# A change to a kernel

A Trainium2 kernel in Tile for eight cores. Each change is traced through the code before it is run; then its result is given, and at the end why.

## The inputs

From the reference program:

~~~python
D_MODEL = 1024
BATCH = 1
SEQ = 512
DEPTH = 2
DEC_BATCH = 1
DEC_SEQ = 256
PAST_LEN = 128
GRID_W = 64
HEAD_DIM = 64
D_FF = 2752
NORM_EPS = 1e-6
ROPE_THETA = 10000.0
Q_BLOCK = 128
NA_HEADS = 8
NA_WIN_ROWS = 8
NA_WIN_COLS = 16
MLA_HEADS = 8
MLA_Q_RANK = 384
MLA_KV_RANK = 256
MLA_NOPE_DIM = 64
MLA_ROPE_DIM = 32
MLA_V_DIM = 64
GQA_HEADS = 16
GQA_KV_HEADS = 4
N_EVEN = (DEPTH + 1) // 2
N_ODD = DEPTH // 2
NA_WIDTH = NA_HEADS * HEAD_DIM
AB_IN_WIDTH = 3 * NA_WIDTH + MLA_Q_RANK + MLA_KV_RANK + MLA_ROPE_DIM
AB_OUT_WIDTH = NA_WIDTH + MLA_HEADS * MLA_V_DIM
C_OUT_WIDTH = GQA_HEADS * HEAD_DIM
C_IN_WIDTH = C_OUT_WIDTH + 2 * GQA_KV_HEADS * HEAD_DIM
kernel_name = "hybrid_grid_encoder_na_mla_gqa"
_drawn_inputs = setup_float32
def setup_float32(seed: int = 0) -> dict:
    key = jax.random.key(0)
    ks = jax.random.split(key, 24)
    def dense(k, shape, fan_in):
        return jax.random.normal(k, shape, jnp.float32) * (fan_in ** -0.5)
    def gain(k, shape):
        return 1.0 + 0.02 * jax.random.normal(k, shape, jnp.float32)
    return {
        "x_prompt": jax.random.normal(ks[0], (BATCH, SEQ, D_MODEL), jnp.float32),
        "x_sample": jax.random.normal(ks[1], (DEC_BATCH, DEC_SEQ, D_MODEL), jnp.float32),
        "norm_ffn1": gain(ks[2], (DEPTH, D_MODEL)),
        "ffn1_wg": dense(ks[3], (DEPTH, D_MODEL, D_FF), D_MODEL),
        "ffn1_wu": dense(ks[4], (DEPTH, D_MODEL, D_FF), D_MODEL),
        "ffn1_wd": dense(ks[5], (DEPTH, D_FF, D_MODEL), D_FF),
        "norm_mix": gain(ks[6], (DEPTH, D_MODEL)),
        "ab_w_in": dense(ks[7], (N_EVEN, D_MODEL, AB_IN_WIDTH), D_MODEL),
        "ab_na_bias": 0.02 * jax.random.normal(ks[8], (N_EVEN, NA_HEADS, 2 * NA_WIN_ROWS - 1, 2 * NA_WIN_COLS - 1), jnp.float32),
        "ab_q_norm": gain(ks[9], (N_EVEN, MLA_Q_RANK)),
        "ab_w_uq": dense(ks[10], (N_EVEN, MLA_Q_RANK, MLA_HEADS * (MLA_NOPE_DIM + MLA_ROPE_DIM)), MLA_Q_RANK),
        "ab_kv_norm": gain(ks[11], (N_EVEN, MLA_KV_RANK)),
        "ab_w_ukv": dense(ks[12], (N_EVEN, MLA_KV_RANK, MLA_HEADS * (MLA_NOPE_DIM + MLA_V_DIM)), MLA_KV_RANK),
        "ab_w_out": dense(ks[13], (N_EVEN, AB_OUT_WIDTH, D_MODEL), AB_OUT_WIDTH),
        "c_w_in": dense(ks[14], (N_ODD, D_MODEL, C_IN_WIDTH), D_MODEL),
        "c_q_norm": gain(ks[15], (N_ODD, HEAD_DIM)),
        "c_k_norm": gain(ks[16], (N_ODD, HEAD_DIM)),
        "c_w_out": dense(ks[17], (N_ODD, C_OUT_WIDTH, D_MODEL), C_OUT_WIDTH),
        "norm_ffn2": gain(ks[18], (DEPTH, D_MODEL)),
        "ffn2_wg": dense(ks[19], (DEPTH, D_MODEL, D_FF), D_MODEL),
        "ffn2_wu": dense(ks[20], (DEPTH, D_MODEL, D_FF), D_MODEL),
        "ffn2_wd": dense(ks[21], (DEPTH, D_FF, D_MODEL), D_FF),
        "final_norm": gain(ks[22], (D_MODEL,)),
    }
def setup_float32(seed=0):
    import zlib
    import numpy as np
    out = dict(_drawn_inputs(seed))
    spreads = {}
    factors = {'norm_ffn1': 4.479,
     'norm_mix': 8.0,
     'ab_na_bias': 8.0,
     'ab_q_norm': 8.0,
     'ab_kv_norm': 8.0,
     'c_q_norm': 8.0,
     'c_k_norm': 8.0,
     'norm_ffn2': 5.111,
     'final_norm': 2.825}
    for name, (base, spread) in spreads.items():
        noise = np.random.default_rng([zlib.crc32(name.encode()), seed]).standard_normal(out[name].shape)
        drawn = base * np.exp(spread * noise) if base else spread * noise
        out[name] = __import__('jax').numpy.asarray(drawn.astype(out[name].dtype))
    for name, factor in factors.items():
        out[name] = (out[name] * factor).astype(out[name].dtype)
    return out
def setup_inputs():
    return {k: jnp.asarray(v).astype(jnp.bfloat16) for k, v in setup_float32(0).items()}
~~~

## The kernel

This version passes the check below. Parts that the changes do not touch are left out, as marked.

~~~python
import numpy as np
import ml_dtypes
import concourse.bass as bass
from concourse import mybir
BF = mybir.dt.bfloat16
F32 = mybir.dt.float32
HF = mybir.dt.float16
RF = mybir.dt.float32r
I32 = mybir.dt.int32
ALU = mybir.AluOpType
ACTF = mybir.ActivationFunctionType
AX = mybir.AxisListType
EPS = 1e-6
KT = 8
DFF = 344
FT = [(0, 128), (128, 128), (256, 88)]
ORD = (2, 0, 1)
# ... lines 18 to 85 left out
class Tasks:
    LAT = {"P": 0.12, "D": 0.14, "A": 0.2, "X": 0.7, "Z": 0.0}
    def __init__(self, slots):
        self.now = 0.0
        self.tasks = []
        self.ev = {}
        self.engine = {e: 0.0 for e in self.LAT}
        self.free = {t: [0.0] * n for t, n in slots.items()}
        self.n = 0
    def spawn(self, prio, gen):
        self.n += 1
        self.tasks.append([prio, self.n, gen, self.now, ("Z", 0.0)])
    def sig(self, name, lat=0.0):
        self.ev[name] = self.now + lat
    def rel(self, tag, lat=0.0):
        self.free[tag].append(self.now + lat)
# ... lines 102 to 113 left out
    def run(self):
        while self.tasks:
            best = None
            for t in self.tasks:
                st = self._start(t)
# ... lines 119 to 121 left out
            now, t = best[0][0], best[1]
# ... lines 123 to 126 left out
            elif w[0] == "alt":
                d, back = min((max(t[3], self.engine[e]) + d, e) for e, d in w[1:])
                self.engine[back] = d
                now = d + self.LAT[back]
            elif not (isinstance(w, tuple) and w[0] == "w"):
                for e, d in [w] if isinstance(w, tuple) else w:
                    if e == "Z":
                        now += d
                    else:
                        now = max(now, self.engine[e]) + d
# ... lines 137 to 142 stand in the diff
                self.tasks.remove(t)
def _na_mask():
    m = np.zeros((128, 2, 40), np.float32)
    for b in range(2):
        for j in range(32):
            col = 32 * b + j
            st = min(max(col - 8, 0), 48)
            for u in range(40):
                k = 24 * b + u
                if not (st <= k < st + 16):
                    m[j::32, b, u] = NEG
    return m
def kernel(tc, ins, outs):
# ... lines 156 to 169 left out
    tpad = nc.dram_tensor("na_pad", [32, 15, 144], BF)
    from contextlib import ExitStack
    ET = mybir.EngineType
    with ExitStack() as es:
        W = es.enter_context(tc.tile_pool(name="w", bufs=1))
        WK = es.enter_context(tc.tile_pool(name="wk", bufs=2))
# ... lines 176 to 182 stand in the diff
        nc.sync.dma_start(out=x_nat[64:96, :], in_=ins["x_sample"][0])
        ident = W.tile([128, 128], BF, name="ident")
        nc.sync.dma_start(out=ident[:], in_=t_ident[:])
        g1_nat = W.tile([16, 128], BF, name="g1_nat")
        nc.scalar.dma_start(out=g1_nat[:], in_=ins["norm_ffn1"].rearrange("l (k p) -> (l k) p", p=128))
        wg, wu, wd = {}, {}, {}
        def ffn_views(i, l):
            wt = W.tile([128, 2 * KT * DFF + 3072], BF, name=f"wt{i}{l}", tag="wt", bufs=3)
            key = (i, l)
            wg[key] = wt[:, 0:KT * DFF].rearrange("p (k f) -> p k f", k=KT)
            wu[key] = wt[:, KT * DFF:2 * KT * DFF].rearrange("p (k f) -> p k f", k=KT)
            v = wt[:, 2 * KT * DFF:].rearrange("p (t d) -> p t d", t=3)
            wd[key] = [v[:, t] for t in range(3)]
            return v
        def load_gu(i, l, nm, dst, gate=None):
# ... lines 198 to 205 left out
        wsg = WK.tile([128, KT, DFF], BF, name="wsg", tag="rv0", bufs=1)
        wsu = WK.tile([128, KT, DFF], BF, name="wsu", tag="rv1", bufs=1)
        wsd = WK.tile([128, 3, 1024], BF, name="wsd", tag="rv2", bufs=1)
# ... lines 209 to 213 left out
        wg[1, 0], wu[1, 0] = (t[:, 0:KT * DFF].rearrange("p (k f) -> p k f", k=KT) for t in wr)
        wd[1, 0] = [wr[0][:, KT * DFF:], wr[1][:, KT * DFF:], wr2[:]]
# ... lines 216 to 222 left out
        for i, nm in enumerate(("c_q_norm", "c_k_norm")):
# ... lines 224 to 228 left out
        ones = W.tile([128, 128], BF, name="ones")
# ... lines 230 to 245 left out
        g_bias = W.tile([128, 2, 12, 40], BF, name="g_bias")
# ... lines 247 to 252 left out
        v_ml = [W.tile([128, 4, 128], HF, name="v_mlp"), W.tile([128, 2, 128], HF, name="v_mls")]
        v_g = []
        kvw = [[W.tile([128, 8, 40], F32, name=f"kvw{b}", tag=f"kvw{b}") for b in range(2)],
               [W.tile([128, 4, 40], F32, name=f"kvws{b}", tag=f"kvws{b}") for b in range(2)]]
        k_ml = [W.tile([128, 512], F32, name="k_mlp", tag="kq0"), W.tile([128, 256], F32, name="k_mls", tag="kq1")]
        k_g = []
        nc.vector.memset(b_sb[:], 0.0)
        for t in v_na[0] + v_na[1]:
            nc.vector.memset(t[:, :, 64:128], 0.0)
        for t in v_ml:
# ... lines 263 to 269 stand in the diff
        xT = [xa[:, c] for c in range(3)]
# ... lines 271 to 294 stand in the diff
        def t_load_mix0():
            yield ("w", ("H", 0, ORD[2]))
            nc.vector.tensor_copy(out=w_c[0:1, 0, 0:1], in_=H[ORD[2]][0][0][0:1, 0, 0:1].bitcast(F32))
# ... lines 298 to 324 left out
            nc.scalar.copy(out=w_uqa[:, :, 96:128], in_=w_uq[:, :, 64:96])
            for o in (64, 96):
                nc.vector.tensor_scalar(out=w_uqb[:, :, o:o + 16], in0=w_uq[:, :, 80:96], scalar1=-1.0, scalar2=None, op0=ALU.mult)
                nc.scalar.copy(out=w_uqb[:, :, o + 16:o + 32], in_=w_uq[:, :, 64:80])
            sig("w0", 0.5)
            yield ("A", 1.4)
            nc.scalar.copy(out=w_na[:], in_=wsn[:])
            sig("wn")
            yield ("X", 5.5)
            yield ("D", 1.14)
            for b in range(2):
# ... lines 336 to 342 stand in the diff
            nc.tensor.transpose(gp2[:], g_nat[:], ident[0:63, 0:63])
            nc.vector.tensor_copy(out=gT[:], in_=gp2[:])
            rel("sm")
            nc.vector.tensor_scalar(out=gT[:, 56:59], in0=gT[:, 56:59], scalar1=float((384 / 1024) ** 0.5 * 96 ** -0.5), scalar2=None, op0=ALU.mult)
            nc.vector.tensor_scalar(out=gT[:, 59:61], in0=gT[:, 59:61], scalar1=float((256 / 1024) ** 0.5), scalar2=None, op0=ALU.mult)
            nc.vector.tensor_scalar(out=gT[:, 61:62], in0=gT[:, 61:62], scalar1=0.125, scalar2=None, op0=ALU.mult)
        def t_load_rest():
            def gate(st, c):
                g = gates[st, c]
                return g.bitcast(F32) if st == 1 else g
            yield ("w", ("H", 1, ORD[2]))
# ... lines 354 to 375 left out
            qz.append(W.tile([128, 2, 512], HF, name="qzp", tag="kq0"))
            qz.append(W.tile([128, 2, 256], HF, name="qzs", tag="kq1"))
            v_g.append(W.tile([128, 4, 2, 128], HF, name="v_gp", tag="vp"))
            v_g.append(W.tile([128, 2, 2, 128], HF, name="v_gs", tag="vs"))
            k_g.append(W.tile([128, 512], HF, name="k_gp", tag="kvw0"))
            k_g.append(W.tile([128, 256], HF, name="k_gs", tag="kvws0"))
# ... lines 382 to 431 left out
        gtab, qz, gates = [], [], {}
        H, C, oTs = [None] * 3, [None] * 3, {}
        def exchange(c, out, in_, rearrange=None, repeat=None, nm=""):
            print("VT", nm + str(c).strip("c"), T.now)
            with tc.collective(replica_groups=GROUPS, shared_outs=[out[:]], sems=1, stream=f"s{c}") as cc:
                inc = cc.remote_dma_broadcast_einops(out[:], in_[:], remote_sem=cc.sems[0], rearrange=rearrange, repeat=repeat)
                cc.wait_inc(cc.sems[0], inc, acquire=[out[:]])
        def rsqrt(y, x, sfx, steps=2):
            t = WK.tile(list(x.shape), F32, name="nt" + sfx, bufs=1)
            yield ("D", 0.1)
            nc.vector.tensor_scalar(out=y.bitcast(I32), in0=x.bitcast(I32), scalar1=-0.5, scalar2=float(0x5F3759DF), op0=ALU.mult, op1=ALU.add)
            for _ in range(steps):
                yield ("D", 0.1)
                nc.vector.tensor_tensor(out=t[:], in0=y, in1=y, op=ALU.mult)
                yield ("D", 0.1)
                nc.vector.scalar_tensor_tensor(out=t[:], in0=x, scalar=-0.5, in1=t[:], op0=ALU.mult, op1=ALU.mult)
                yield ("D", 0.1)
                nc.vector.scalar_tensor_tensor(out=y, in0=t[:], scalar=1.5, in1=y, op0=ALU.add, op1=ALU.mult)
        MM = 0.131
        def copy(eng, out, in_):
            if eng == "A":
                nc.scalar.copy(out=out, in_=in_)
            else:
                nc.vector.tensor_copy(out=out, in_=in_)
        def mm_k(out, w_of, Hk):
            n, m = len(Hk), len(Hk[0])
            for k in range(n):
                if k * m % 8 == 0:
                    yield ("P", min(8, (n - k) * m) * MM)
                for i in range(m):
                    nc.tensor.matmul(out, lhsT=w_of(k), rhs=Hk[k][i], start=(k == 0 and i == 0), stop=(k == n - 1 and i == m - 1))
# ... lines 463 to 468 stand in the diff
            nc.vector.tensor_tensor(out=xg[:], in0=x, in1=G_NORM[st].unsqueeze(2).to_broadcast([128, 8, 32]), op=ALU.mult)
            done.append(xg)
            sig(("xg", st, c))
        def norm_steps(st, c):
            x = xT[c]
            yield ("A", 0.31)
            sq = WK.tile([128, 8, 32], BF, name=f"sq{c}", bufs=1)
            nc.scalar.activation(out=sq[:], in_=x, func=ACTF.Square)
            T.now -= 0.5
            done = []
            spawn(-100, t_xg(st, x, done, c))
            T.now += 0.5
            yield ("acq", "sm")
            yield ("P", 0.22)
            ss = PS.tile([128, 32], F32, name="ss", tag="sm")
            for k in range(KT):
                nc.tensor.matmul(ss[:], lhsT=ones[:], rhs=sq[:, k, :], start=(k == 0), stop=(k == KT - 1))
            yield ("D", 0.1)
            rs = WK.tile([128, 32], F32, name=f"rs{c}", bufs=1)
            xe = WK.tile([128, 32], F32, name=f"xe{c}", bufs=1)
            nc.vector.tensor_scalar(out=xe[:], in0=ss[:], scalar1=EPS, scalar2=None, op0=ALU.add)
            rel("sm")
            yield from rsqrt(rs[:], xe[:], f"n{c}")
            yield ("w", ("xg", st, c))
            xg = done[0]
            yield from gather_steps(st, c, xg, rs[:])
            rel("xg")
        def gather_steps(st, c, xg, rs):
            split = st < 2
            rb = rs.unsqueeze(1).to_broadcast([128, 8, 32])
            yield ("D", 0.34)
            dt = RF if split else HF
            h = WK.tile([128, 8, 32], dt, name=f"h{c}", tag=f"h{c}", bufs=1)
            nc.vector.tensor_tensor(out=h[:], in0=xg[:], in1=rb, op=ALU.mult)
            if st == 6:
                yield from finish(c, h)
                return
# ... lines 506 to 511 stand in the diff
            yield ("X", 2.92 if split else 1.46)
            if st >= 1:
                gates[st, c] = Hn[0:1, 0, 0, 0:1]
            sig(("H", st, c))
        def t_post(st, c, send, scale):
            dt = send.dtype
            yield ("Z", 0.35)
            recv = WK.tile([128, 8, 256], dt, name=f"rv{c}", tag=f"rv{c}", bufs=1)
            exchange(c, recv, send.rearrange("p r k j -> p r (k j)"), rearrange="R p S f -> S p R f", nm="rv")
            yield ("X", 1.46 if dt == HF else 2.92)
            x = xT[c].rearrange("p k j -> p (k j)")
            if dt == HF:
# ... lines 524 to 529 left out
                nc.vector.scalar_tensor_tensor(out=x, in0=acc[:], scalar=scale, in1=x, op0=ALU.mult, op1=ALU.add)
                rel("sm")
            else:
                yield ("D", 1.14)
                nc.vector.tensor_tensor(out=recv[:, 0:4, :], in0=recv[:, 0:4, :], in1=recv[:, 4:8, :], op=ALU.add)
                yield ("D", 0.6)
                nc.vector.tensor_tensor(out=recv[:, 0:2, :], in0=recv[:, 0:2, :], in1=recv[:, 2:4, :], op=ALU.add)
                yield ("D", 0.34)
                nc.vector.tensor_tensor(out=recv[:, 0, :], in0=recv[:, 0, :], in1=recv[:, 1, :], op=ALU.add)
                yield ("D", 0.34)
# ... lines 540 to 555 stand in the diff
            yield ("X", 1.46)
            if c < 2:
                dst = outs[0][0].rearrange("(r c p) d -> c p r d", r=8, c=2)[c]
            else:
                dst = outs[1][0].rearrange("(r p) d -> p r d", r=8)
# ... lines 561 to 569 stand in the diff
                        nc.tensor.matmul(ps[:, e, :], lhsT=w_of(t, dt), rhs=rhs_of(t), start=(t == 0), stop=(t == nk - 1))
                eng = yield ("alt", ("A", 0.48), ("D", 0.6))
# ... lines 572 to 578 stand in the diff
            nc.scalar.activation(out=th[0:fn, :], in_=ps[0:fn, 0, :], func=ACTF.Tanh, scale=0.5)
            yield ("D", 0.34)
            ga = WK.tile([128, 256], F32, name="ga", bufs=2)
# ... lines 582 to 588 stand in the diff
            yield ("w", ("H", st, c))
            yield ("acq", "fg")
# ... lines 591 to 598 stand in the diff
            rel("fg")
            yield ("w", ("act", id(act)))
            send = WK.tile([128, 8, 8, 32], F32 if st == 0 else HF, name=f"send{c}", tag=f"H{c}", bufs=1)
            yield from down(lambda t, dt: wd[key][t][0:FT[t][1], dt * 128:(dt + 1) * 128], lambda t: act[0:FT[t][1], t, :], 3, send)
            rel("act")
            T.ev.pop(("act", id(act)))
            spawn(-100, t_post(st, c, send, 0.25))
        def t_out_proj(st, c, w):
            for a in range(2):
                yield ("w", ("o", st, c, a))
            send = WK.tile([128, 8, 8, 32], HF, name=f"send{c}", tag=f"H{c}", bufs=1)
            yield from down(lambda t, dt: w[:, dt * 128:(dt + 1) * 128], lambda t: oTs[st, c][:], 1, send)
            spawn(-100, t_post(st, c, send, 1.0))
# ... lines 612 to 644 stand in the diff
            hl = WK.tile([128, 2, 8, 32], HF, name="hl", bufs=2)
            nc.scalar.copy(out=hl[:, 0], in_=h[:])
# ... lines 647 to 655 stand in the diff
                        nc.tensor.matmul(pl[:, m], lhsT=w_c[:, k, m * 128:(m + 1) * 128], rhs=hl[:, i, k, :], start=(k + i == 0), stop=(k + i == KT))
            yield ("A", 0.23)
            sq = WK.tile([128, 5, 32], F32, name="sqc", bufs=2)
            nc.scalar.activation(out=sq[:], in_=pl[:, 0:5, :], func=ACTF.Square)
            yield ("A", 0.12)
            cT = WK.tile([128, 11, 32], HF, name=f"cT{c}", bufs=1)
            nc.scalar.copy(out=cT[:, 5, :], in_=pl[:, 5, :])
# ... lines 663 to 669 stand in the diff
            for g, (a, b) in enumerate(((0, 3), (3, 5))):
                for m in range(a, b):
                    nc.tensor.matmul(ss[:, g, :], lhsT=ones_f[:], rhs=sq[:, m, :], start=(m == a), stop=(m == b - 1))
# ... lines 673 to 675 left out
            nc.vector.tensor_scalar(out=xe[:, 0, :], in0=ss[:, 0, :], scalar1=EPS * 384 / 1024, scalar2=None, op0=ALU.add)
            nc.vector.tensor_scalar(out=xe[:, 1, :], in0=ss[:, 1, :], scalar1=EPS * 256 / 1024, scalar2=None, op0=ALU.add)
            rel("sm")
            yield from rsqrt(rs[:], xe[:], f"c{c}")
# ... lines 680 to 691 left out
        q0 = {}
        def q0_tile(c):
            if c not in q0:
                if c < 2:
                    qa = WK.tile([128, 2, 256], F32, name="qna", tag="grs", bufs=1)
                    qb = WK.tile([128, 2, 256], F32, name="qml", tag="gxe", bufs=1)
                    q0[0], q0[1] = (qa[:, 0], qb[:, 0]), (qa[:, 1], qb[:, 1])
                    nc.vector.memset(qa[64:128], 0.0)
                else:
                    qa = WK.tile([128, 2, 256], F32, name="qs", tag="gk", bufs=1)
                    q0[2] = (qa[:, 0], qa[:, 1])
                    nc.vector.memset(qa[64:128, 0], 0.0)
            return q0[c]
        def t_na_proj(c):
# ... lines 706 to 713 stand in the diff
            if c < 2:
                cp = [(q[0:64], None), (kvw[0][c][:, :, 8 * c:8 * c + 32], kv),
                      (kvw[0][1][:, :, 0:8], kv[:, :, 24:32]) if c == 0 else (kvw[0][0][:, :, 32:40], kv[:, :, 0:8])]
            else:
                kv = ps[:, 1, :].rearrange("p (r u) -> p r u", r=4)
                cp = [(q[0:64].rearrange("p (b r j) -> p b r j", b=2, r=4), None)] + [(kvw[1][b][:], kv[:, :, 24 * b:24 * b + 40]) for b in range(2)]
            for o, i in cp:
                eng = yield ("alt", ("A", 0.28), ("D", 0.3))
                if i is not None:
                    copy(eng, o, i)
                    continue
                i = ps[0:64, 0, :] if c < 2 else ps[0:64, 0, :].rearrange("p (r b j) -> p b r j", b=2, r=4)
                if eng == "A":
# ... lines 727 to 756 stand in the diff
            t1 = WK.tile([128, 256], F32, name="mt1", tag="th", bufs=2)
# ... lines 758 to 817 stand in the diff
            for t in range(kt):
                nc.tensor.matmul(o[:], lhsT=v_na[s][b][:, t, :], rhs=PTn[0:80, t, :], start=(t == 0), stop=False)
            for t in range(nm // 128):
                nc.tensor.matmul(o[:], lhsT=v_ml[s][:, t, :], rhs=PTm[:, t, :], start=False, stop=(t == nm // 128 - 1))
            rel("PT")
            rel("PT")
            eng = yield ("alt", ("A", 0.2), ("D", 0.2))
            if s == 0:
# ... lines 826 to 833 stand in the diff
            s, o = (0, c * 256) if c < 2 else (1, 0)
            yield ("w", ("H", 4, c))
# ... lines 836 to 843 stand in the diff
            sq = WK.tile([128, 2, 256], BF, name="gsq", bufs=2)
            nc.scalar.activation(out=sq[:], in_=ps[:], func=ACTF.Square)
            yield ("D", 0.6)
            y2 = WK.tile([128, 2, 256], HF, name="gy2", bufs=2)
            nc.vector.tensor_tensor(out=y2[:], in0=ps[:], in1=stab[:, :, c, :], op=ALU.mult)
            yield ("D", 0.6)
            y1 = WK.tile([128, 2, 256], HF, name="gy1", bufs=2)
            nc.vector.tensor_tensor(out=y1[:], in0=ps[:], in1=ctab[:, :, c, :], op=ALU.mult)
# ... lines 852 to 858 stand in the diff
            ss = PS.tile([128, 2, 2, 2], F32, name="gss", tag="sm")
            for i in range(2):
                for a in range(2):
                    nc.tensor.matmul(ss[:, i, a, :], lhsT=sq[:, i, a * 128:a * 128 + 128], rhs=ind_m[:], start=True, stop=True)
            yield ("D", 0.1)
            rs = rsq[c] = WK.tile([128, 2, 2, 2], F32, name=f"gr{c}", bufs=1)
# ... lines 865 to 873 stand in the diff
                eng = yield ("alt", ("A", 0.27), ("D", 0.33))
                copy(eng, qz[s][64 * u:64 * u + 64, u, o:o + 256], rot[64 * u:64 * u + 64, 0, :])
            yield from rsqrt(rs[:], xe[:], f"g{c}")
            yield ("D", 0.4)
            dg = WK.tile([128, 2, 128], F32, name="gdg", bufs=2)
            for a in range(2):
                nc.vector.tensor_scalar(out=dg[:, a], in0=ident_f[:], scalar1=rs[:, 1, a, 0:1], scalar2=1024.0, op0=ALU.mult, op1=ALU.mult)
# ... lines 881 to 887 stand in the diff
            nc.tensor.matmul(bc[:], lhsT=ones_f[:], rhs=dg[:].rearrange("p a b -> p (a b)"), start=True, stop=True)
            for h in (0, 64):
                yield ("D", 0.34)
                nc.vector.tensor_tensor(out=k_g[s][h:h + 64, o:o + 256], in0=kr[:], in1=bc[0:64, :], op=ALU.mult)
            rel("sm")
            rel("gq")
# ... lines 894 to 956 stand in the diff
        for i, c in enumerate(ORD):
            for st, key in ((0, (1, 0)), (2, (2, 0)), (3, (1, 1)), (5, (2, 1))):
                spawn(st * 10 + i, t_ffn(st, c, key))
            spawn(10 + i, t_na_proj(c))
            spawn(10 + i, t_mla_proj(c))
            spawn(40 + i, t_gqa_proj(c))
            for a in range(2):
                spawn(13 + i, t_ab_attn(c, a))
                spawn(43 + i, t_gqa_attn(c, a))
            spawn(8 + i, t_out_proj(1, c, w_abo))
            spawn(38 + i, t_out_proj(4, c, w_co))
# ... lines 968 to 971 left out
~~~

## The check

Each version is built for the chip and then run in the instruction-level simulator with its race detector on. The run must end, and the outputs must be finite and agree with the reference within bounds. A version can fail by a data race, a semaphore race, a deadlock, NaN or inf, wrong values, a read of memory that it has not written, or a refusal by the build. The simulator fills memory that was never written with NaN and refuses most reads of bytes that still belong to an earlier tile. Tile gives a tile its slot at its first write; tiles of one tag take their slots in the order in which the code first writes them, while other ready work may be reordered; a deadlock over slots is found when the kernel is built.

## Change 1, to the kernel above

~~~diff
--- before.py
+++ after.py
@@ -137,6 +137,7 @@
                         self.engine[e] = now
                         now += self.LAT[e]
             self.now = t[3] = now
+            self.prio = t[0]
             try:
                 t[4] = t[2].send(back)
             except StopIteration:
@@ -176,7 +177,7 @@
         PS = es.enter_context(tc.tile_pool(name="ps", bufs=2, space=bass.MemoryType.PSUM))
         es.enter_context(tc.manual_schedule(engines={ET.PE, ET.Activation, ET.DVE, ET.SP}))
         pid = nc.sync.partition_id()
-        T = Tasks({"gu": 2, "dn": 2, "s": 2, "sm": 2, "act": 2, "xg": 3, "P": 3, "PT": 4, "att": 3, "gq": 2, "fg": 1})
+        T = Tasks({"b": 6, "sm": 2, "act": 2, "xg": 3, "P": 4, "PT": 6, "att": 4, "pair": 3, "gq": 2, "fg": 1})
         sig, rel, spawn = T.sig, T.rel, T.spawn
         x_nat = WK.tile([96, 1024], BF, name="x_nat", tag="H1", bufs=1)
         nc.sync.dma_start(out=x_nat[0:64, :], in_=ins["x_prompt"][0])
@@ -263,7 +264,7 @@
             nc.vector.memset(t[:, :, 0:64], 0.0)
         nc.vector.memset(w_uqb[:, :, 0:64], 0.0)
         nc.vector.memset(w_c[:, :, 640:704], 0.0)
-        xps = PS.tile([128, 8, 96], BF, name="xps", tag="gu")
+        xps = PS.tile([128, 8, 96], BF, name="xps", tag="b", bufs=6)
         for k in range(KT):
             nc.tensor.transpose(xps[:, k, :], x_nat[:, k * 128:(k + 1) * 128], ident[0:96, 0:96])
         xa = W.tile([128, 3, 8, 32], F32, name="xa")
@@ -271,24 +272,8 @@
         gps = PS.tile([128, 16], BF, name="gps", tag="sm")
         nc.tensor.transpose(gps[:], g1_nat[:], ident[0:16, 0:16])
         gT1 = W.tile([128, 16], F32, name="gT1")
-        nc.vector.tensor_copy(out=xa[:], in_=xps[:].rearrange("p k (c j) -> p c k j", c=3))
-        nc.vector.tensor_copy(out=gT1[:], in_=gps[:])
-        sqa = WK.tile([128, 8, 3, 32], BF, name="sqa", tag="th", bufs=2)
-        nc.scalar.activation(out=sqa[:].rearrange("p k c j -> p c k j"), in_=xa[:], func=ACTF.Square)
-        ssa = PS.tile([128, 96], F32, name="ssa", tag="sm")
-        for k in range(KT):
-            nc.tensor.matmul(ssa[:], lhsT=ones[:], rhs=sqa[:, k].rearrange("p c j -> p (c j)"), start=(k == 0), stop=(k == KT - 1))
-        rsa = W.tile([128, 96], F32, name="rsa")
-        xea = WK.tile([128, 96], F32, name="xea", tag="xe0", bufs=1)
-        nc.vector.tensor_scalar(out=xea[:], in0=ssa[:], scalar1=EPS, scalar2=None, op0=ALU.add)
-        nc.scalar.copy(out=wg[1, 0], in_=wsg[:])
-        nc.scalar.copy(out=wu[1, 0], in_=wsu[:])
-        for t, fn in enumerate((128, 128, 88)):
-            nc.scalar.copy(out=wd[1, 0][t][0:fn], in_=wsd[0:fn, t])
         ident_h = W.tile([128, 128], HF, name="ident_h")
-        nc.scalar.copy(out=ident_h[:], in_=ident[:])
         ident_f = W.tile([128, 128], F32, name="ident_f")
-        nc.scalar.copy(out=ident_f[:], in_=ident[:])
         gT = W.tile([128, 63], F32, name="gT")
         G_NORM = [gT1[:, 0:8], gT[:, 16:24], gT[:, 32:40], gT[:, 8:16], gT[:, 24:32], gT[:, 40:48], gT[:, 48:56]]
         w_ab = ins["ab_w_in"][0].rearrange("(k p) f -> p k f", p=128)
@@ -336,7 +321,7 @@
                 nc.vector.tensor_tensor(out=g_bias[:, b], in0=g_raw[:, b], in1=mask_t[:, b].unsqueeze(1).to_broadcast([128, 12, 40]), op=ALU.add)
             sig("bias")
         def t_gains():
-            yield ("Z", 14.0)
+            yield ("Z", 13.0)
             yield ("acq", "sm")
             yield [("P", 0.05), ("D", 0.4)]
             gp2 = PS.tile([128, 63], BF, name="gp2", tag="sm")
@@ -463,6 +448,8 @@
         def r8(ap):
             return ap.rearrange("p (r j) -> p r j", r=8)
         def t_xg(st, x, done, c):
+            if st == 0:
+                yield ("w", "g1")
             yield ("acq", "xg")
             yield ("D", 0.34)
             xg = WK.tile([128, 8, 32], F32, name="xg", bufs=3)
@@ -506,6 +493,15 @@
             if st == 1:
                 spawn(-50, t_mla_own(c, h))
             yield ("Z", 0.35)
+            if st == 0 and c == ORD[0]:
+                Hs = WK.tile([128, 2, 8, 4, 32], dt, name=f"H{c}", tag=f"H{c}", bufs=1)
+                for i in range(2):
+                    exchange(c if i == 0 else "x", Hs[:, i].rearrange("p r k j -> p r (k j)"), h[:, 4 * i:4 * i + 4].rearrange("p k j -> p (k j)"), repeat="R p f -> S p R f", nm="H")
+                H[c] = [[Hs[:, k // 4, :, k % 4, :]] for k in range(KT)]
+                yield ("X", 1.46)
+                sig(("H", st, c))
+                yield ("X", 1.46)
+                return
             Hn = WK.tile([128, 8, 8, 32], dt, name=f"H{c}", tag=f"H{c}", bufs=1)
             exchange(c, Hn.rearrange("p r k j -> p r (k j)"), h.rearrange("p k j -> p (k j)"), repeat="R p f -> S p R f", nm="H")
             H[c] = [[Hn[:, :, k, :]] for k in range(KT)]
@@ -540,16 +536,16 @@
                 nc.vector.scalar_tensor_tensor(out=x, in0=recv[:, 0, :], scalar=scale, in1=x, op0=ALU.mult, op1=ALU.add)
             yield from norm_steps(st + 1, c)
         def finish(c, h):
-            yield ("acq", "s")
+            yield ("acq", "b")
             yield ("P", 0.8)
-            pp = PS.tile([32, 8, 128], HF, name="py", tag="s")
+            pp = PS.tile([32, 8, 128], HF, name="py", tag="b", bufs=6)
             for k in range(KT):
                 nc.tensor.transpose(pp[:, k, :], h[:, k, :], ident_h[:])
             yield ("D", 0.6)
             yn = WK.tile([32, 1024], BF, name=f"yn{c}", tag=f"H{c}", bufs=1)
             nc.vector.tensor_copy(out=yn[:, 0:512].rearrange("p (k d) -> p k d", k=4), in_=pp[:, 0:4])
             nc.scalar.copy(out=yn[:, 512:1024].rearrange("p (k d) -> p k d", k=4), in_=pp[:, 4:8])
-            rel("s", 0.1)
+            rel("b", 0.1)
             yield ("Z", 0.35)
             Y = W.tile([32, 8, 1024], BF, name=f"Y{c}", tag="wt", bufs=3)
             exchange(c, Y, yn, repeat="R p f -> S p R f", nm="Y")
@@ -561,9 +557,9 @@
             nc.sync.dma_start(out=dst, in_=Y[:])
         def down(w_of, rhs_of, nk, send):
             for d2 in range(4):
-                yield ("acq", "dn")
+                yield ("acq", "b")
                 yield ("P", 2 * nk * MM)
-                ps = PS.tile([128, 2, 256], F32, name="dn", tag="dn")
+                ps = PS.tile([128, 2, 256], F32, name="dn", tag="b", bufs=6)
                 for e in range(2):
                     dt = d2 * 2 + e
                     for t in range(nk):
@@ -572,7 +568,7 @@
                 o = send[:, :, d2 * 2:d2 * 2 + 2, :].rearrange("p r d j -> p d r j")
                 i = ps[:].rearrange("p d (r j) -> p d r j", r=8)
                 copy(eng, o, i)
-                rel("dn")
+                rel("b")
         def t_act(ps, act, f, fn):
             yield ("A", 0.27)
             th = WK.tile([128, 256], F32, name="th", bufs=2)
@@ -582,7 +578,7 @@
             nc.vector.scalar_tensor_tensor(out=ga[0:fn, :], in0=th[0:fn, :], scalar=1.0, in1=ps[0:fn, 0, :], op0=ALU.add, op1=ALU.mult)
             yield ("D", 0.34)
             nc.vector.tensor_tensor(out=act[0:fn, f, :], in0=ps[0:fn, 1, :], in1=ga[0:fn, :], op=ALU.mult)
-            rel("gu")
+            rel("b")
             if f == 2:
                 sig(("act", id(act)))
         def t_ffn(st, c, key):
@@ -591,8 +587,8 @@
             yield ("acq", "act")
             act = WK.tile([128, 3, 256], RF if st == 0 else HF, name="act", bufs=2)
             for f, (f0, fn) in enumerate(FT):
-                yield ("acq", "gu")
-                ps = PS.tile([128, 2, 256], F32, name="gu", tag="gu")
+                yield ("acq", "b")
+                ps = PS.tile([128, 2, 256], F32, name="gu", tag="b", bufs=6)
                 for g, w in ((0, wg[key]), (1, wu[key])):
                     yield from mm_k(ps[0:fn, g, :], lambda k: w[:, k, f0:f0 + fn], H[c])
                 spawn(-10, t_act(ps, act, f, fn))
@@ -612,33 +608,33 @@
         def softmax_steps(S, nk, kt, kn, sc=None):
             w = nk / 512
             yield ("D", 0.1 + 0.5 * w)
-            nm = WK.tile([128, 1], F32, name="nm", bufs=4)
+            nm = WK.tile([128, 1], F32, name="nm", bufs=6)
             nc.vector.reduce_max(out=nm[:], in_=S, axis=AX.X, negate=True)
             if sc is not None:
                 yield ("D", 0.07)
                 nc.vector.tensor_scalar(out=nm[:], in0=nm[:], scalar1=sc, scalar2=None, op0=ALU.mult)
             yield ("acq", "P")
             yield ("A", 0.1 + 0.4 * w)
-            P = WK.tile([128, 512], HF, name="P", bufs=3)
-            l = WK.tile([128, 1], F32, name="l", bufs=4)
+            P = WK.tile([128, 512], HF, name="P", bufs=4)
+            l = WK.tile([128, 1], F32, name="l", bufs=6)
             nc.scalar.activation(out=P[:, 0:nk], in_=S, func=ACTF.Exp, bias=nm[:], scale=1.0 if sc is None else sc, accum_out=l[:])
-            rel("gu")
+            rel("b")
             yield ("D", 0.08)
-            rl = WK.tile([128, 1], F32, name="rl", bufs=4)
+            rl = WK.tile([128, 1], F32, name="rl", bufs=6)
             nc.vector.reciprocal(out=rl[:], in_=l[:])
             yield ("D", 0.08 + 0.2 * w)
             nc.vector.tensor_scalar(out=P[:, 0:nk], in0=P[:, 0:nk], scalar1=rl[:], scalar2=None, op0=ALU.mult)
-            yield ("acq", "s")
+            yield ("acq", "b")
             yield ("P", 0.09 * kt)
-            pp = PS.tile([128, 4, 128], HF, name="pp", tag="s")
+            pp = PS.tile([128, 4, 128], HF, name="pp", tag="b", bufs=6)
             for t in range(kt):
                 nc.tensor.transpose(pp[0:kn, t, :], P[:, t * kn:(t + 1) * kn], ident_h[:])
             rel("P")
             yield ("acq", "PT")
             eng = yield ("alt", ("A", 0.1 + 0.1 * kt), ("D", 0.07 + 0.14 * kt))
-            PT = WK.tile([128, 4, 128], HF, name="PT", bufs=4)
+            PT = WK.tile([128, 4, 128], HF, name="PT", bufs=6)
             copy(eng, PT[0:kn, 0:kt, :], pp[0:kn, 0:kt, :])
-            rel("s")
+            rel("b")
             return PT
         def t_mla_own(c, h):
             yield ("A", 0.31)
@@ -647,9 +643,9 @@
             yield ("D", 0.34)
             nc.vector.tensor_tensor(out=hl[:, 1], in0=h[:], in1=hl[:, 0], op=ALU.subtract)
             yield ("w", "w0")
-            yield ("acq", "gu")
+            yield ("acq", "b")
             yield ("P", 2.54)
-            pl = PS.tile([128, 6, 32], F32, name="pc", tag="gu")
+            pl = PS.tile([128, 6, 32], F32, name="pc", tag="b", bufs=6)
             for m in range(6):
                 for k in range(KT):
                     for i in range(2):
@@ -663,7 +659,7 @@
             yield ("D", 0.23)
             cg = WK.tile([128, 5, 32], F32, name="cg", bufs=2)
             nc.vector.tensor_tensor(out=cg[:], in0=pl[:, 0:5, :], in1=gT[:, 56:61].unsqueeze(2).to_broadcast([128, 5, 32]), op=ALU.mult)
-            rel("gu")
+            rel("b")
             yield ("acq", "sm")
             yield ("P", 0.4)
             ss = PS.tile([128, 2, 32], F32, name="ssc", tag="sm")
@@ -706,8 +702,8 @@
             yield ("w", ("H", 1, c))
             yield ("w", "wn")
             q = q0_tile(c)[0]
-            yield ("acq", "gu")
-            ps = PS.tile([128, 2, 256], F32, name="qkv", tag="gu")
+            yield ("acq", "b")
+            ps = PS.tile([128, 2, 256], F32, name="qkv", tag="b", bufs=6)
             for g, w in ((1, w_na[:, :, 64:192]), (0, w_na[:, :, 0:128])):
                 yield from mm_k(ps[:, g, :], lambda k: w[:, k, :], H[c])
             kv = r8(ps[:, 1, :])
@@ -727,30 +723,30 @@
                     nc.scalar.activation(out=o, in_=i, func=ACTF.Copy, scale=0.125)
                 else:
                     nc.vector.tensor_scalar(out=o, in0=i, scalar1=0.125, scalar2=None, op0=ALU.mult)
-            rel("gu")
+            rel("b")
             sig(("na", c))
         def t_na_v(s):
             for c in ((0, 1), (2,))[s]:
                 yield ("w", ("na", c))
             n = 4 if s == 0 else 2
             for b in range(2):
-                yield ("acq", "s")
+                yield ("acq", "b")
                 yield ("P", n * 0.13)
-                pp = PS.tile([128, 4, 128], F32, name="ppv", tag="s")
+                pp = PS.tile([128, 4, 128], F32, name="ppv", tag="b", bufs=6)
                 kv = kvw[s][b].rearrange("p r u -> p (r u)")
                 for t in range(n):
                     nc.tensor.transpose(pp[0:80, t, :], kv[:, 80 * t:80 * t + 80], ident_f[:])
                 eng = yield ("alt", ("A", 0.33), ("D", 0.35))
                 copy(eng, v_na[s][b][:, :, 0:64], pp[0:80, 0:n, 64:128])
-                rel("s")
+                rel("b")
             sig(("nav", s))
         def t_mla_proj(c):
             s, o = (0, c * 256) if c < 2 else (1, 0)
             yield ("w", ("C", c))
             yield ("w", "wn")
             q = q0_tile(c)[1]
-            yield ("acq", "gu")
-            ps = PS.tile([128, 2, 256], F32, name="mq", tag="gu")
+            yield ("acq", "b")
+            ps = PS.tile([128, 2, 256], F32, name="mq", tag="b", bufs=6)
             for g, w in ((0, w_uqa), (1, w_uqb)):
                 yield from mm_k(ps[:, g, :], lambda k: w[:, k, :], [[C[c][:, :, k, :], C[c][:, :, 6 + k, :]] for k in range(3)])
             yield ("D", 0.68)
@@ -758,60 +754,79 @@
             t2 = WK.tile([128, 256], F32, name="mt2", tag="ga", bufs=2)
             nc.vector.tensor_tensor(out=t1[:], in0=ps[:, 0, :], in1=mcq_t[:, c, :], op=ALU.mult)
             nc.vector.tensor_tensor(out=t2[:], in0=ps[:, 1, :], in1=msq_t[:, c, :], op=ALU.mult)
-            rel("gu")
+            rel("b")
             yield ("D", 0.34)
             if c < 2:
                 nc.vector.tensor_tensor(out=q, in0=t1[:], in1=t2[:], op=ALU.add)
             else:
                 v = lambda a: a[:].rearrange("p (r b j) -> p b r j", b=2, r=4)
                 nc.vector.tensor_tensor(out=q.rearrange("p (b r j) -> p b r j", b=2, r=4), in0=v(t1), in1=v(t2), op=ALU.add)
-            yield ("acq", "gu")
-            pk = PS.tile([128, 256], F32, name="mk", tag="gu")
+            yield ("acq", "b")
+            pk = PS.tile([128, 256], F32, name="mk", tag="b", bufs=6)
             yield from mm_k(pk[:], lambda k: w_ukv[:, k, :], [[C[c][:, :, 3 + k, :], C[c][:, :, 9 + k, :]] for k in range(2)])
             yield ("A", 0.5)
             kv = WK.tile([128, 256], HF, name="mkv", bufs=1)
             nc.scalar.copy(out=kv[:], in_=pk[:])
             nc.scalar.copy(out=k_ml[s][0:64, o:o + 256], in_=pk[0:64, :])
-            rel("gu")
+            rel("b")
             yield ("D", 0.34)
             nc.vector.tensor_tensor(out=r8(k_ml[s][64:128, o:o + 256]), in0=C[c][64:128, :, 5, :], in1=r8(mck_t[64:128, c, :]), op=ALU.mult)
-            yield ("acq", "s")
+            yield ("acq", "b")
             yield ("P", 0.15)
-            pv = PS.tile([128, 2, 128], HF, name="pvm", tag="s")
+            pv = PS.tile([128, 2, 128], HF, name="pvm", tag="b", bufs=6)
             for a in range(2):
                 nc.tensor.transpose(pv[:, a, :], kv[:, a * 128:a * 128 + 128], ident_h[:])
             yield ("D", 0.2)
             t0 = o // 128
             nc.vector.tensor_copy(out=v_ml[s][:, t0:t0 + 2, 64:128], in_=pv[:, :, 64:128])
-            rel("s")
+            rel("b")
             sig(("ml", c))
+        def t_na_head(c, a, PTs):
+            s = 0 if c < 2 else 1
+            b = c if s == 0 else a
+            nr = 8 if s == 0 else 4
+            nk = nr * 40
+            m0 = (4 - 4 * a) if s == 0 else 4
+            yield ("acq", "att")
+            yield ("acq", "b")
+            yield ("P", 0.82 * nk / 320)
+            S = PS.tile([128, 512], F32, name="Sna", tag="b", bufs=6)
+            nc.tensor.matmul(S[:, 0:nk], lhsT=ident[:], rhs=g_bias[:, b, m0:m0 + nr, :].rearrange("p m u -> p (m u)"), start=True, stop=False)
+            nc.tensor.matmul(S[:, 0:nk], lhsT=q0[c][0][:, a * 128:a * 128 + 128], rhs=kvw[s][b].rearrange("p r u -> p (r u)"), start=False, stop=True)
+            PTs[0] = yield from softmax_steps(S[:, 0:nk], nk, nr // 2, 80)
+            rel("att")
+            sig(("pt", 1, c, a, 0))
+        def t_mla_head(c, a, PTs):
+            s = 0 if c < 2 else 1
+            nm = 512 if s == 0 else 256
+            yield ("acq", "att")
+            yield ("acq", "b")
+            yield ("P", 1.05 * nm / 512)
+            S = PS.tile([128, 512], F32, name="Sml", tag="b", bufs=6)
+            nc.tensor.matmul(S[:, 0:nm], lhsT=q0[c][1][:, a * 128:a * 128 + 128], rhs=k_ml[s][:], start=True, stop=True)
+            PTs[1] = yield from softmax_steps(S[:, 0:nm], nm, nm // 128, 128)
+            rel("att")
+            sig(("pt", 1, c, a, 1))
         def t_ab_attn(c, a):
             s = 0 if c < 2 else 1
             yield ("w", ("nav", s))
             yield ("w", "bias")
             for cc in ((0, 1), (2,))[s]:
                 yield ("w", ("ml", cc))
-            yield ("acq", "att")
             if a == 0:
                 oTs[1, c] = WK.tile([128, 256], HF, name=f"oT{c}", tag=f"oT{c}", bufs=1)
-            oT, (qn, qm) = oTs[1, c], q0[c]
+            oT = oTs[1, c]
             b = c if s == 0 else a
             nr = 8 if s == 0 else 4
-            nk = nr * 40
             kt = nr // 2
-            m0 = (4 - 4 * a) if s == 0 else 4
-            yield ("acq", "gu")
-            yield ("P", 0.82 * nk / 320)
-            S = PS.tile([128, 512], F32, name="Sna", tag="gu")
-            nc.tensor.matmul(S[:, 0:nk], lhsT=ident[:], rhs=g_bias[:, b, m0:m0 + nr, :].rearrange("p m u -> p (m u)"), start=True, stop=False)
-            nc.tensor.matmul(S[:, 0:nk], lhsT=qn[:, a * 128:a * 128 + 128], rhs=kvw[s][b].rearrange("p r u -> p (r u)"), start=False, stop=True)
-            PTn = yield from softmax_steps(S[:, 0:nk], nk, kt, 80)
             nm = 512 if s == 0 else 256
-            yield ("acq", "gu")
-            yield ("P", 1.05 * nm / 512)
-            S2 = PS.tile([128, 512], F32, name="Sml", tag="gu")
-            nc.tensor.matmul(S2[:, 0:nm], lhsT=qm[:, a * 128:a * 128 + 128], rhs=k_ml[s][:], start=True, stop=True)
-            PTm = yield from softmax_steps(S2[:, 0:nm], nm, nm // 128, 128)
+            yield ("acq", "pair")
+            PTs = [None, None]
+            spawn(T.prio, t_na_head(c, a, PTs))
+            spawn(T.prio, t_mla_head(c, a, PTs))
+            for u in range(2):
+                yield ("w", ("pt", 1, c, a, u))
+            PTn, PTm = PTs
             yield ("acq", "sm")
             yield ("P", 0.066 * (kt + nm // 128))
             o = PS.tile([128, 128], F32, name="o", tag="sm")
@@ -826,8 +841,8 @@
                 copy(eng, oT[:, a * 128:a * 128 + 128], o[:])
             else:
                 copy(eng, oT[:].rearrange("p (r b j) -> p b r j", r=4, b=2)[:, a], o[:].rearrange("p (r j) -> p r j", r=4))
+            rel("pair")
             rel("sm")
-            rel("att")
             sig(("o", 1, c, a))
         rsq = {}
         def t_gqa_proj(c):
@@ -836,8 +851,8 @@
             yield ("w", "qz")
             yield ("acq", "gq")
             ctab, stab = gtab[0][:, 0], gtab[0][:, 1]
-            yield ("acq", "gu")
-            ps = PS.tile([128, 2, 256], F32, name="gp", tag="gu")
+            yield ("acq", "b")
+            ps = PS.tile([128, 2, 256], F32, name="gp", tag="b", bufs=6)
             for i in (1, 0):
                 yield from mm_k(ps[:, i, :], lambda k: w_g[0][:, k, 128 * i:128 * i + 128], H[c])
             yield ("A", 0.48)
@@ -852,7 +867,7 @@
             yield ("A", 0.27)
             xb = WK.tile([128, 256], HF, name="gxb", bufs=2)
             nc.scalar.copy(out=xb[:], in_=ps[:, 1, :])
-            rel("gu")
+            rel("b")
             spawn(-20, t_gqa_v(c, xb))
             yield ("acq", "sm")
             yield ("P", 0.3)
@@ -865,9 +880,9 @@
             xe = WK.tile([128, 2, 2, 2], F32, name="gx", bufs=2)
             nc.vector.tensor_scalar(out=xe[:], in0=ss[:], scalar1=EPS, scalar2=None, op0=ALU.add)
             rel("sm")
-            yield ("acq", "dn")
+            yield ("acq", "b")
             yield ("P", 0.53)
-            rot = PS.tile([128, 2, 256], F32, name="grot", tag="dn")
+            rot = PS.tile([128, 2, 256], F32, name="grot", tag="b", bufs=6)
             nc.tensor.matmul(rot[:].rearrange("p a b -> p (a b)"), lhsT=ident_h[:], rhs=y1[:].rearrange("p a b -> p (a b)"), start=True, stop=False)
             nc.tensor.matmul(rot[:].rearrange("p a b -> p (a b)"), lhsT=swap_m[:], rhs=y2[:].rearrange("p a b -> p (a b)"), start=False, stop=True)
             for u in range(2):
@@ -881,7 +896,7 @@
             yield ("A", 0.27)
             kr = WK.tile([64, 256], F32, name="gkr", bufs=2)
             nc.scalar.copy(out=kr[:], in_=rot[0:64, 1, :])
-            rel("dn")
+            rel("b")
             yield ("acq", "sm")
             yield ("P", 0.55)
             bc = PS.tile([128, 256], F32, name="gbc", tag="sm")
@@ -894,63 +909,84 @@
             sig(("gk", c))
         def t_gqa_v(c, xb):
             s, o = (0, c * 256) if c < 2 else (1, 0)
-            yield ("acq", "s")
+            yield ("acq", "b")
             yield ("P", 0.15)
-            pv = PS.tile([128, 2, 128], HF, name="pvg", tag="s")
+            pv = PS.tile([128, 2, 128], HF, name="pvg", tag="b", bufs=6)
             for a in range(2):
                 nc.tensor.transpose(pv[:, a, :], xb[:, a * 128:a * 128 + 128], ident_h[:])
             yield ("A", 0.4)
             t0 = o // 128
             for u in range(2):
                 nc.scalar.copy(out=v_g[s][:, t0:t0 + 2, u, 64 * u:64 * u + 64], in_=pv[:, :, 64:128])
-            rel("s")
+            rel("b")
             sig(("gv", c))
+        def t_gqa_head(c, a, u, PTs):
+            s, o = (0, c * 256) if c < 2 else (1, 0)
+            nk = 512 if s == 0 else 256
+            yield ("acq", "att")
+            yield ("acq", "b")
+            yield ("P", 0.26 * nk / 512)
+            S = PS.tile([128, 512], F32, name="Sg", tag="b", bufs=6)
+            nc.tensor.matmul(S[:, 0:nk], lhsT=qz[s][:, u, o + a * 128:o + a * 128 + 128], rhs=k_g[s][:], start=True, stop=True)
+            PTs[u] = yield from softmax_steps(S[:, 0:nk], nk, nk // 128, 128, sc=rsq[c][:, 0, a, u:u + 1])
+            rel("att")
+            sig(("pt", 4, c, a, u))
         def t_gqa_attn(c, a):
-            s, o = (0, c * 256) if c < 2 else (1, 0)
+            s = 0 if c < 2 else 1
             for cc in ((0, 1), (2,))[s]:
                 yield ("w", ("gk", cc))
                 yield ("w", ("gv", cc))
-            yield ("acq", "att")
             if a == 0:
                 oTs[4, c] = WK.tile([128, 256], HF, name=f"oT{c}", tag=f"oT{c}", bufs=1)
             oT = oTs[4, c]
-            nk = 512 if s == 0 else 256
-            PTs = []
+            n = (512 if s == 0 else 256) // 128
+            yield ("acq", "pair")
+            PTs = [None, None]
             for u in range(2):
-                yield ("acq", "gu")
-                yield ("P", 0.26 * nk / 512)
-                S = PS.tile([128, 512], F32, name="Sg", tag="gu")
-                nc.tensor.matmul(S[:, 0:nk], lhsT=qz[s][:, u, o + a * 128:o + a * 128 + 128], rhs=k_g[s][:], start=True, stop=True)
-                PT = yield from softmax_steps(S[:, 0:nk], nk, nk // 128, 128, sc=rsq[c][:, 0, a, u:u + 1])
-                PTs.append(PT)
+                spawn(T.prio, t_gqa_head(c, a, u, PTs))
+            for u in range(2):
+                yield ("w", ("pt", 4, c, a, u))
             yield ("acq", "sm")
-            yield ("P", 0.132 * (nk // 128))
+            yield ("P", 0.132 * n)
             ops = PS.tile([128, 128], F32, name="o", tag="sm")
-            n = nk // 128
             for u in range(2):
                 for t in range(n):
                     nc.tensor.matmul(ops[:], lhsT=v_g[s][:, t, u, :], rhs=PTs[u][:, t, :], start=(u == 0 and t == 0), stop=(u == 1 and t == n - 1))
             rel("PT")
             rel("PT")
+            rel("pair")
             eng = yield ("alt", ("A", 0.2), ("D", 0.2))
             copy(eng, oT[:, a * 128:a * 128 + 128], ops[:])
             rel("sm")
-            rel("att")
             sig(("o", 4, c, a))
-        for _ in rsqrt(rsa[:], xea[:], "a"):
-            pass
-        def t_norm0(c):
-            yield ("acq", "xg")
-            yield ("D", 0.34)
-            xg = WK.tile([128, 8, 32], F32, name="xg", bufs=3)
-            nc.vector.tensor_tensor(out=xg[:], in0=xT[c], in1=G_NORM[0].unsqueeze(2).to_broadcast([128, 8, 32]), op=ALU.mult)
-            yield from gather_steps(0, c, xg, rsa[:, 32 * c:32 * c + 32])
-            rel("xg")
-        T.now = 9.2
-        for c in ORD:
-            spawn(-100, t_norm0(c))
-        T.now = 10.0
-        T.engine = {e: 10.0 for e in T.engine}
+        def t_start(c):
+            yield ("D", 0.33)
+            nc.vector.tensor_copy(out=xT[c], in_=xps[:, :, 32 * c:32 * c + 32])
+            if c == ORD[0]:
+                spawn(-90, t_gain1())
+            yield from norm_steps(0, c)
+        def t_gain1():
+            yield ("D", 0.08)
+            nc.vector.tensor_copy(out=gT1[:], in_=gps[:])
+            sig("g1")
+        def t_widen():
+            yield ("Z", 0.8)
+            yield ("A", 2.4)
+            nc.scalar.copy(out=wg[1, 0], in_=wsg[:])
+            yield ("A", 2.4)
+            nc.scalar.copy(out=wu[1, 0], in_=wsu[:])
+            for t, fn in enumerate((128, 128, 88)):
+                yield ("A", 0.95)
+                nc.scalar.copy(out=wd[1, 0][t][0:fn], in_=wsd[0:fn, t])
+            yield ("A", 0.2)
+            nc.scalar.copy(out=ident_h[:], in_=ident[:])
+            yield ("A", 0.2)
+            nc.scalar.copy(out=ident_f[:], in_=ident[:])
+        T.now = 4.95
+        T.engine = {e: 4.95 for e in T.engine}
+        for i, c in enumerate(ORD):
+            spawn(-100 + i, t_start(c))
+        spawn(-50, t_widen())
         spawn(-200, t_gains())
         spawn(-200, t_load_mix0())
         spawn(-200, t_load_rest())
~~~

### Trace

**Step 1. Hunks in order.**
- `run`: `self.prio = t[0]` before `send`.
- Slot model: `gu/dn/s` become `"b": 6`; P 4, PT 6, att 4, new `pair` 3.
- `xps` moves to PSUM tag `b`.
- Setup: the joint norm (`sqa`, `ssa`, `rsa`, `xea`) goes; the `xa`, `gT1`, widening and identity copies move into tasks.
- `t_gains` delay 14 to 13.
- `t_xg` waits for `g1` at stage 0.
- `gather_steps`: at stage 0 for c=2, `H2` is sent as two exchanges, streams `s2` and `sx`.
- `finish`, `down`, `t_act`, `t_ffn`, projections and `softmax_steps`: tag `b`; nm/l/rl 6, P 4, PT 6.
- Attention splits into head tasks plus a joining task.
- New `t_start`, `t_gain1`, `t_widen`; clock starts at 4.95.

**Step 2. PSUM space.** Before: 2+2+2+2 = 8 banks. Now `b` 6 and `sm` 2, again 8. Largest `b` tiles: [128,2,256] F32 = 2048 bytes; `xps` 8·96·2 = 1536; `py` 8·128·2 = 2048. Each fits one bank, and every printed call names `bufs=6`.

**Step 3. SBUF space.** P grows by 1 KiB, PT by 2 KiB, the [128,1] tiles slightly. `rsa`, the `nta` scratch, the larger `xe0` and the 1536-byte `th` slots go, about 2 KiB back. Net growth is near 1 KiB; the total cannot be formed.

**Step 4. Do `xps` and `gps`, which the slot model does not count, block a slot?** `t_start(2)` takes DVE 4.95 to 5.28, `t_start(0)` to 5.61, `t_start(1)` to 5.94. The first `b` acquisition follows an H event near 11, so `xps` has had all its readers by then. For `gps`: `ss` of c=2 takes the second `sm` slot near 5.93; `t_gain1` gets DVE near 5.94; `ss` of c=0 comes near 6.26. With `t_gain1` ahead of the DVE reads of `ss`, its copy reads only `gps` and needs no later PE work. No cycle.

**Step 5. Is `gT1` written before `t_xg` reads it?** `yield ("w", "g1")` stands before the multiply, and `sig("g1")` follows `nc.vector.tensor_copy(out=gT1[:], in_=gps[:])`. Both are DVE instructions whose dependency Tile tracks. `xT[c]` is filled by `t_start(c)` before `norm_steps` squares it; each [128,8,32] region is its own c. `ones[:]` and `sq` are BF as in later stages.

**Step 6. Are widened weights written before they are read in code order?** `t_widen` takes ACT near 6.06: `wg` until 8.46, `wu` until 10.86, then three `wd` copies to about 13.7, then the identities. H of c=2: `ss` near 6.27, `xe` and seven rsqrt steps to about 8.2, multiply to 8.67, `Z` to 9.02, then 1.46+0.7 gives 11.18. The first `wg` matmul is written after that; `wu` about 1 us later. `down` needs all three f blocks, about 7 us further, beyond 13.7. `ident_h` and `ident_f` are read in the printed code only from stage 1. Rows 88 to 127 of `wd[..][2]` are unread because of `0:FT[t][1]`.

**Step 7. The split H.** `Hs` is [128,2,8,4,32]: 2·8·4·32 = 2048 elements, the old size. Exchange i=0 sends `h[:, 0:4]` (128 elements) to `Hs[:, 0]`, [128,8,128]; i=1 the rest. Readers: k=0 gives `Hs[:,0,:,0,:]`, k=3 `Hs[:,0,:,3,:]`, k=4 `Hs[:,1,:,0,:]`, k=7 `Hs[:,1,:,3,:]`; each is [128,8,32] with the right rows. `sig` comes after half the modelled transfer, but both exchanges are already written, and each carries `cc.wait_inc(..., acquire=[out[:]])` on its own semaphore. So a k=4 matmul waits for the second. The destinations do not overlap. The Trainium skill's DMA page says that separate DMAs are unordered and only the completion semaphore tells of landing; one semaphore per exchange satisfies that. `gates` is stored only for st ≥ 1, and `t_load_mix0` indexes H of c=1, unsplit.

**Step 8. Can the attention resources lock?** A pair holds up to two PTs; three pairs need at most 6, and PT has 6. Four heads in `att` against P=4 means no head waits for P for ever. A head holds a `b` bank for S, frees it after the Exp, and only then asks for another. The printed tasks that hold a `b` bank while waiting: `t_gqa_proj` frees `ps` before `sm`, `rot` before the next `sm`; `t_mla_own` frees `pl` before `sm`. nm, l, rl: at most four heads alive, six buffers.

**Step 9. Does the head task see the right state?** `t_ab_attn` waits for `nav`, `bias` and `ml` before spawning, so `q0[c]`, `kvw` and `k_ml` exist. Event names carry stage, c, a and u, so none collide. `T.prio` holds the parent's priority, because `run` sets it just before `send`. For a=0 and a=1 the priorities tie and a=0 was spawned first, so `oTs` exists for a=1. `rsq[c]` in `sc` is finished before `("gk", c)`.

**Step 10. Are releases after the last reader?** S: `reduce_max` and Exp both precede `rel("b")`. `ps` in `t_mla_proj`: t1 and t2 precede it. `pk`: both copies. `rot`: the two qz copies and `kr`. PT: the output matmuls precede both releases. All in order.

**Step 11. Which buffers had `gu`=2 as a hidden bound?** `th`, `ga` (bufs 2), `sqc`, `cg` (2) and `mkv` (1) are not in the slot model. With six banks the PE may run ahead. Could three `th` tiles be first written before the first is read? One f block costs 16·0.131 = 2.1 us of PE, while Tanh and the two DVE steps take about 1.3 us at priority -10, so the first is read before the third. `t_mla_proj` spends 12·0.131 = 1.6 us on PE against 0.68+0.34 us of DVE. `t_mla_own` takes 2.54 us on PE each. A large DVE backlog would be needed to invert these. An inversion on `mkv` or `th` is a wait, a deadlock only if the reader sits behind the blocked engine. The full schedule cannot be worked out from the printed lines, so this stays a residue.

**Step 12. Weighing.** No certain fault was found. The riskiest new access is the matmul on `Hs[:, 1]`, signalled early and closed by the second exchange's `wait_inc` with `acquire`. Second is the lost `gu` bound on unmodelled buffers, which would show as a deadlock. Numerics stay the same as before, with the same two rsqrt steps. The forecast is a pass, with deadlock as the likeliest alternative.

Verdict before the run: it passes the check (chance of passing: 73 in 100).

### Result

The version passed the check.

## Why change 1 passed

A near version read memory that it had not written, or went out of bounds:

~~~text
concourse.bass_interp.WorkerFailure: Worker process crashed during simulation: 3 (exit code 1), 4 (exit code 1), 5 (exit code 1), 6 (exit code 1), 7 (exit code 1), 8 (exit code 1)
Worker 3 raised RuntimeError: Attempt to read data for sbuf tensor gT1_181 (id: 40) accessed memory that's uninitialized
(The other workers' errors are in this exception's `raised`, and on stderr.)
~~~

From that version to this one:

~~~diff
--- before.py
+++ after.py
@@ -449,4 +449,6 @@
             return ap.rearrange("p (r j) -> p r j", r=8)
         def t_xg(st, x, done, c):
+            if st == 0:
+                yield ("w", "g1")
             yield ("acq", "xg")
             yield ("D", 0.34)
@@ -967,4 +969,5 @@
             yield ("D", 0.08)
             nc.vector.tensor_copy(out=gT1[:], in_=gps[:])
+            sig("g1")
         def t_widen():
             yield ("Z", 0.8)
~~~

The place most easily broken is the first use of `gT1`. The change moves its only write, `nc.vector.tensor_copy(out=gT1[:], in_=gps[:])`, out of the setup, where it stood ahead of every task, into the spawned task `t_gain1`. Its readers at stage 0 are the three `t_xg` tasks, through `G_NORM[st]`, which slices `gT1`. `t_xg` is spawned at priority -100 with its clock set back by 0.5, and `t_gain1` at -90, so the model can emit the multiply first.

Tile takes dependencies from the order in which the code writes instructions. A read emitted before the write therefore gets no edge to it, and finds bytes that nothing has filled. The near version lacked exactly `yield ("w", "g1")` and `sig("g1")`, and its worker 3 stopped on `gT1_181`, "uninitialized". That rule rests on the language's dependency tracking; the message shows the result.

Here `t_xg` at st == 0 cannot be resumed until `t_gain1` has emitted its copy and run `sig("g1")`. The write then precedes all three multiplies in code order, and Tile orders the rest. The halves of `H2` hold likewise: each exchange has its own `cc.sems[0]` and `acquire=[out[:]]`, which delays this core's later reads of that half until its count arrives.

On a chip. No chip run of this version is shown, and a pass in the simulator leaves that open.

The trace in hindsight. The forecast was right. Step 5 decided it: it quoted the wait on `g1` and the signal after the copy, the two lines missing from the near version. Two are inexact against the printed code. Step 6 left out the 0.2 that `now += self.LAT[e]` adds after each ACT step, so in the model `wu` ends no sooner than 11.06 and the third `wd` copy no sooner than 14.51; both still precede their first readers by the step's own count. Step 8's list of tasks that hold a `b` bank while waiting omits `softmax_steps`, which holds the bank of `S` across `yield ("acq", "P")` and that of `pp` across `yield ("acq", "PT")`; its counts of four P and six PT still keep either wait from blocking.

The riskiest access was ranked as the matmul on `Hs[:, 1]`; the near run shows that the moved `gT1` write was at least as exposed. Step 11 rested on a guess at the schedule: buffers outside the slot model, such as `th` and `mkv`, lost the bound of two `gu` slots. The pass settles that no deadlock came of it in this build. Step 3's space total, left unformed, is settled too, since the build accepted it.

To carry over. When a setup write is moved into a spawned task of a hand-written schedule, check that the write is emitted before every task's read of the buffer, by a trace of the emission order or by a wait for an event signalled after that write, because priorities and model times, which choose the emission order, need not put the write first.
